# A change to a kernel

A Trainium2 kernel in raw Bass. Each change is traced through the code before it is run; then its result is given, and at the end why.

## The inputs

From the reference program:

~~~python
D_MODEL = 2048
BATCH = 1
SEQ = 256
DEPTH = 1
MIX_WIDTH = D_MODEL
HEAD_DIM = 128
DELTA_WIDTH = MIX_WIDTH // 2
N_DELTA_HEADS = DELTA_WIDTH // HEAD_DIM
DILATED_WIDTH = MIX_WIDTH - DELTA_WIDTH
N_DILATED_HEADS = DILATED_WIDTH // HEAD_DIM
DILATION_PAIRS = ((128, 1), (512, 4), (2048, 16))
N_BRANCH = 3
ATTN_BLOCK = 128
DELTA_CHUNK = 64
SHORT_CONV_WIDTH = 5
FFN_CONV_WIDTH = 3
D_FF = 5632
ROPE_THETA = 500000.0
ROT_DIM = HEAD_DIM // 4
NORM_EPS = 1e-6
NEG_INF = -1e30
PROJ_WIDTH = 4 * DELTA_WIDTH + 4 * N_DELTA_HEADS + 3 * N_BRANCH * DILATED_WIDTH
CTX_LEN = 256
GRID_W = 64
W_BRANCH = D_MODEL // 2
NA_HEADS = 16
NA_HEAD_DIM = W_BRANCH // NA_HEADS
NA_WIN_H = 8
NA_WIN_W = 16
POOL_WINDOWS = (2, 4, 8, 16)
POOL_GROUPS = len(POOL_WINDOWS)
POOL_GROUP_DIM = W_BRANCH // POOL_GROUPS
RWKV_HEAD_DIM = 64
RWKV_HEADS = W_BRANCH // RWKV_HEAD_DIM
RWKV_LORA = 64
RMS_EPS = 1e-6
LNX_EPS = 64e-5
NEG_INF_2 = -1e30
D_IN = int(sum(IN_SIZES))
def setup_inputs(seed=0):
    out = dict(first_inputs(seed))
    for name, value in second_inputs(seed + 1).items():
        if name != "x":
            out[name + "_2"] = value
    return out
def setup_inputs(seed=0):
    import zlib
    import numpy as np
    out = dict(_drawn_inputs(seed))
    spreads = {}
    factors = {'norm_mix_w': 3.861,
     'delta_norm_w': 6.03,
     'norm_ffn_w': 3.936,
     'norm_final_w': 2.72,
     'norm_g_2': 3.874,
     'b_mod_2': 3.989,
     'na_rpb_2': 200.0,
     'pool_scale_2': 17.894,
     'rw_w2_2': 8.0,
     'rw_k_k_2': 38.0,
     'rw_k_a_2': 4.713,
     'rw_lnx_g_2': 64.0,
     'rw_lnx_b_2': 200.0}
    for name, (base, spread) in spreads.items():
        noise = np.random.default_rng([zlib.crc32(name.encode()), seed]).standard_normal(out[name].shape)
        drawn = base * np.exp(spread * noise) if base else spread * noise
        out[name] = jnp.asarray(drawn.astype(out[name].dtype))
    for name, factor in factors.items():
        out[name] = (out[name] * factor).astype(out[name].dtype)
    return out
~~~

## The kernel

This version passes the check below. Parts that the changes do not touch are left out, as marked.

~~~python
import concourse.bass as bass
from concourse import mybir
import numpy as np
F32 = mybir.dt.float32
FR = mybir.dt.float32r
I32 = mybir.dt.int32
ACT = mybir.ActivationFunctionType
ALU = mybir.AluOpType
AX = mybir.AxisListType
P = 128
D = 2048
KT = D // P
T = 256
TT = T // P
HEADS = 8
DFF = 5632
FT = DFF // P
# ... lines 18 to 20 left out
NBR = 3
# ... lines 22 to 25 left out
WT = 8
class Chain:
    def __init__(self, eng, sem):
        self.eng, self.sem, self.n, self.it, self.per = eng, sem, 0, None, 0
    def enter(self, it, per):
        self.it, self.per, self.base = it, per, self.n
    def leave(self, trips):
        assert self.n - self.base == self.per, (self.sem, "per iteration", self.n - self.base)
        self.n = self.base + self.per * trips
        self.it = None
# ... lines 36 to 39 left out
def at(p, add=0, div=1, mul=1):
    k, it, per = p
    v = (k // div + add) * mul
    return v if it is None else it * (per // div * mul) + v
# ... lines 44 to 81 left out
def pool_matrices():
    s, t = np.arange(T)[:, None], np.arange(T)[None, :]
    out = np.zeros((T, 4, T), np.float32)
    for g, win in enumerate((2, 4, 8, 16)):
        lo, hi = np.maximum(t - win // 2, 0), np.minimum(t + win // 2, T)
# ... lines 87 to 92 left out
    for b, (window, dil) in enumerate(((128, 1), (512, 4), (2048, 16))):
# ... lines 94 to 98 left out
def program(nc, a, out):
    base = -(-nc.sbuf_base // 64) * 64
    sems, mem = {}, {}
    def S(name):
        if name not in sems:
            sems[name] = nc.alloc_semaphore(name)
        return sems[name]
    def place(name, kb, shape, dtype=F32):
        mem[name] = nc.alloc_sbuf_tensor_at(name, shape, dtype, offset=base + int(kb * 1024))
        return mem[name]
    cc, ncc = const_columns()
    ring = place("ring", 0, [P, 2, KT * P])
    w_hi = place("w_hi", 16, [P, 2, KT * P], FR)
    w_lo = place("w_lo", 32, [P, 2, KT * P], FR)
# ... lines 113 to 139 left out
    mixed = place("mixed", W0 + 16, [P, KT, T])
# ... lines 141 to 156 left out
    sq = place("sq", I0, [P, KT, T])
# ... lines 158 to 166 stand in the diff
        n += per * trips
    total = n
    def act_split(act, p, w=KT * P):
        s = p[0] % 2
        act.wait_ge(S(f"panel_loaded{s}"), at(p, 1, 2, 16))
        act.wait_ge(S("panel_used"), at(p, 1))
        nc.scalar.copy(w_hi[:, s, 0:w], ring[:, s, 0:w]).then_inc(S("panel_hi"), 1)
    def dve_split(dve, p, w=KT * P):
        s = p[0] % 2
        dve.wait_ge(S("panel_hi"), at(p, 1))
        nc.vector.tensor_tensor(w_lo[:, s, 0:w], ring[:, s, 0:w], w_hi[:, s, 0:w].bitcast(F32),
                                ALU.subtract).then_inc(S("panel_split"), 1)
    def ahead(p, k=2):
        return (p[0] + k, p[1], p[2])
    def tick(eng, split, p, w=KT * P):
        split(eng, ahead(p), w)
    def project(pe, p, rhs, out_ap, tiles=KT):
        s = p[0] % 2
        pe.wait_ge(S("panel_split"), at(p, 3))
        pe.wait_ge(S("proj_read"), at(p, 1))
        for k in range(tiles):
            hi, lo = w_hi[:, s, k * P:(k + 1) * P], w_lo[:, s, k * P:(k + 1) * P]
            xh, xl = rhs(k)
            nc.tensor.matmul(out_ap, hi, xh, start=k == 0, stop=False)
            nc.tensor.matmul(out_ap, hi, xl, start=False, stop=False)
            last = nc.tensor.matmul(out_ap, lo, xh, start=False, stop=k == tiles - 1)
        last.then_inc(S("panel_used"), 1)
    def project2(pe, p, rhs, bank):
# ... lines 195 to 197 left out
        for k in range(KT):
            hi, lo = w_hi[:, s, k * P:(k + 1) * P], w_lo[:, s, k * P:(k + 1) * P]
# ... lines 200 to 206 left out
    pbank = lambda p, n=T: banks[6 + p[0] % 2][:, 0:n]
    bars = {}
    def barrier(eng):
        bars[id(eng)] = bars.get(id(eng), 0) + 1
        eng.drain().then_inc(S("phase_done"), 1)
        eng.wait_ge(S("phase_done"), 4 * bars[id(eng)])
# ... lines 213 to 344 left out
                nc.gpsimd.tensor_tensor(M_[:, h], N_[:, h], bc(C("merge", l)), ALU.mult).then_inc(S("inv_pool"), 1)
    def sg_half(sg, h, add=1):
# ... lines 347 to 362 left out
        act.sem_inc(S("proj_read"), 1)
# ... lines 364 to 469 left out
    def delta_act(act, it):
        for k in range(16):
# ... lines 472 to 481 stand in the diff
                act.wait_ge(S("convolved"), at((k + 1, it, 12)))
                nc.scalar.activation(qkv[:, k, :], qkv[:, k, :], ACT.Silu).then_inc(S("silued"), 1)
        n1 = lambda k, per: at((k, it, per))
# ... lines 485 to 527 left out
    def delta_dve(dve, ch, it):
        ch(nc.vector.memset(raw[:, :, 0:2], 0.0))
        ch(nc.vector.memset(raw[:, :, T + 2:T + 4], 0.0))
        for k in range(16):
            p = (first["delta"] + k, it, 16)
            if k < 12:
# ... lines 534 to 540 stand in the diff
                                                          ALU.mult, ALU.add)
# ... lines 542 to 632 left out
                nc.gpsimd.tensor_tensor(NT[:, d], NT[:, d], bc(C("before", d)), ALU.mult).then_inc(S("nt_ready"), 1)
# ... lines 634 to 671 left out
    def hd(it, u, per, k):
        return at((u * per + k, it, 2 * per))
    def dil_pe(pe, it):
# ... lines 675 to 687 stand in the diff
                    last = nc.tensor.transpose(b4(4 + m // 4)[:, m % 4, :], VC[u][:, b, t * P:(t + 1) * P], C("ident"))
# ... lines 689 to 695 stand in the diff
                                            QK[u][:, 2 * b, q * P:(q + 1) * P], QK[u][:, 2 * b + 1, :],
                                            start=True, stop=True)
                last.then_inc(S("scored"), 1)
        def turn_p(u):
            for q in range(TT):
                pe.wait_ge(S("p_ready"), hd(it, u, 2, q + 1))
                for m in range(2 * NBR):
# ... lines 703 to 710 stand in the diff
            last.then_inc(S("dil_mixed"), 1)
        for u in range(2):
            for k in range(9):
                p = (first["dil"] + u * 9 + k, it, 18)
# ... lines 715 to 801 left out
    def whole_act(act, c, src, sem):
        act.wait_ge(S(sem), c)
        nc.scalar.copy(x_hi[:, :, :], src[:, :, :]).then_inc(S("whole_hi"), 1)
    def whole_dve(dve, n, src):
        dve.wait_ge(S("whole_hi"), n)
        nc.vector.tensor_tensor(x_lo[:, :, :], src[:, :, :], x_hi[:, :, :].bitcast(F32), ALU.subtract).then_inc(S("whole_ready"), 1)
# ... lines 808 to 811 left out
    def add_act(act, name, it):
        for k in range(2):
            p = (first[name] + k, it, 2)
            act.wait_ge(S("proj_read"), at(p, 3))
            tick(act, act_split, p)
    def add_dve(dve, name, it):
        for k in range(2):
            p = (first[name] + k, it, 2)
            dve.wait_ge(S("panel_used"), at(p, 3))
            xc = x[:, bass.ds(it * 2 + k, 1), :]
            nc.vector.tensor_tensor(xc, pbank(p).rearrange("p (a t) -> p a t", a=1), xc, ALU.add).then_inc(S("proj_read"), 1)
            tick(dve, dve_split, p)
    h_hi = place("h_hi", W0 + 16, [P, FT, T], FR)
# ... lines 825 to 842 stand in the diff
            nc.scalar.copy(h_hi[:, bass.ds(it * 2 + j, 1), :], fcv[:, j, 0:1, :]).then_inc(S("up_hi"), 1)
# ... lines 844 to 850 stand in the diff
                ch(nc.vector.tensor_scalar(fcv[:, j, g, :], fraw[:, j, g, 0:T], w(0), None, ALU.mult))
                ch(nc.vector.scalar_tensor_tensor(fcv[:, j, g, :], fraw[:, j, g, 1:1 + T], w(1), fcv[:, j, g, :],
# ... lines 853 to 858 stand in the diff
            dve.wait_ge(S("up_hi"), at((j + 1, it, 2)))
            nc.vector.tensor_tensor(h_lo[:, bass.ds(it * 2 + j, 1), :], fcv[:, j, 0:1, :],
                                    h_hi[:, bass.ds(it * 2 + j, 1), :].bitcast(F32), ALU.subtract).then_inc(S("h_ready"), 1)
    NC8, NP22 = 8, 22
    def down_pe(pe, it):
        for g in range(NC8 * FT):
# ... lines 865 to 867 left out
            if g % KT == 0:
                pe.wait_ge(S("panel_split"), at(p, 3))
            if kt == 0:
                pe.wait_ge(S("down_read"), at((c, it, NC8), 1))
            o = banks[6 + c % 2][:, 0:T]
            hi, lo = (w[:, s, (g % KT) * P:(g % KT + 1) * P] for w in (w_hi, w_lo))
# ... lines 874 to 887 left out
    def down_dve(dve, it):
        c = 0
        for k in range(NP22):
            tick(dve, dve_split, (first["down"] + k, it, NP22))
            while c < NC8 and (c + 1) * FT <= (k + 1) * KT:
                dve.wait_ge(S("down_ready"), at((c + 1, it, NC8)))
                xc = x[:, bass.ds(it * NC8 + c, 1), :]
                nc.vector.tensor_tensor(xc, banks[6 + c % 2][:, 0:T].rearrange("p (a t) -> p a t", a=1), xc,
                                        ALU.add).then_inc(S("down_read"), 1)
                c += 1
    small2 = place("small2", 87.3125, [P, 480])
    s2 = lambda at_, n: small2[:, at_:at_ + n]
# ... lines 900 to 915 stand in the diff
    m_lo = place("m_lo", 124, [P, KT, T], FR)
    xc = place("xc", 140, [P, KT, T])
# ... lines 918 to 947 stand in the diff
            last = nc.tensor.matmul(banks[0][:, 0:T], C("ones"), sq2[:, k, :], start=k == 0, stop=k == KT - 1)
        last.then_inc(S("ss_ready"), 1)
    def norm2_act(act, n, src, c, hi):
# ... lines 951 to 955 left out
        if hi is not None:
            act.wait_ge(S("modulated"), c + 1)
            nc.scalar.copy(hi[:, :, :], sq2[:, :, :]).then_inc(S("mod_hi"), 1)
    def norm2_dve(dve, ch, n, src, c, hi, lo):
        dve.wait_ge(S("ss_ready"), n)
        nc.vector.tensor_scalar(rstd2[:, :], banks[0][:, 0:T], 1.0 / D, EPS, ALU.mult, ALU.add).then_inc(S("var_ready"), 1)
# ... lines 962 to 972 left out
        nc.vector.tensor_tensor(lo[:, :, :], sq2[:, :, :], hi[:, :, :].bitcast(F32), ALU.subtract).then_inc(S("mod_split"), 1)
# ... lines 974 to 984 left out
# ... lines 985 to 997 stand in the diff
                    nc.tensor.matmul(banks[2 * h + q][:, :], NAQ[u][r, q * P:(q + 1) * P], NAK[u][r, :],
                                     start=True, stop=True).then_inc(S("n_scored"), 1)
        def turn_p(u):
            for h in range(2):
                for q in range(TT):
                    pe.wait_ge(S("np_ready"), hd(it, u, 4, 2 * h + q + 1))
                    for m in range(4):
# ... lines 1005 to 1013 stand in the diff
# ... lines 1014 to 1033 left out
    def na_act(act, it):
        def exps(u):
            for h in range(2):
                for q in range(TT):
                    act.wait_ge(S("nmax_ready"), hd(it, u, 4, 2 * h + q + 1))
# ... lines 1039 to 1041 left out
        def copy_p(u):
            for h in range(2):
                for q in range(TT):
                    act.wait_ge(S("np_turned"), hd(it, u, 4, 2 * h + q + 1))
                    nc.scalar.copy(NPT[:, h, :, q * P:(q + 1) * P], b4(2 * h + q)).then_inc(S("npt_ready"), 1)
        for u in range(2):
            for k in range(4):
# ... lines 1049 to 1055 stand in the diff
                tick(act, act_split, p)
# ... lines 1057 to 1060 left out
            act.wait_ge(S("nv_turned"), hd(it, u, 1, 1))
            nc.scalar.copy(NVT[u][:, :, :], b4(4)).then_inc(S("nvt_ready"), 1)
        exps(1)
        copy_p(1)
    def na_dve(dve, ch, it):
        def masked(u):
            for h in range(2):
                for q in range(TT):
                    c = 2 * h + q
                    dve.wait_ge(S("n_scored"), hd(it, u, 4, c + 1))
                    if h == 0 and q == 0:
                        dve.wait_ge(S("bias_ready"), hd(it, u, 1, 1))
# ... lines 1073 to 1085 left out
        def put(u):
            dve.wait_ge(S("na_mixed"), hd(it, u, 1, 1))
            dve.wait_ge(S("proj_read"), at((first["na"] + u * 4 + 3, it, 8), 3))
            nc.vector.tensor_tensor(B24[:, bass.ds(it * 2 + u, 1), :], banks[5][:, 0:T].rearrange("p (a t) -> p a t", a=1),
                                    NAG[u][:, :].rearrange("p (a t) -> p a t", a=1), ALU.mult).then_inc(S("na_out"), 1)
# ... lines 1091 to 1101 left out
        scaled(1)
# ... lines 1103 to 1109 stand in the diff
                v = NBI[u][:, h, :].rearrange("p (d c) -> p d c", d=6)
                last = nc.gpsimd.tensor_tensor(v, v, NCM[:, :].rearrange("p (a c) -> p a c", a=1).to_broadcast([P, 6, GRID]),
# ... lines 1112 to 1120 left out
    def pool_pe(pe, it):
        for k in range(4):
            p = (first["pool"] + k, it, 4)
# ... lines 1124 to 1130 stand in the diff
        last.then_inc(S("u_turned"), 1)
# ... lines 1132 to 1143 left out
    def pool_act(act, it):
        n = at((1, it, 1))
# ... lines 1146 to 1152 stand in the diff
                nc.scalar.activation(PG[:, k - 2, :], pbank(p), ACT.Silu).then_inc(S("proj_read"), 1)
            tick(act, act_split, p)
        act.wait_ge(S("u_turned"), n)
        nc.scalar.copy(PUT[:, :, :], banks[0][:, :].rearrange("p (t c) -> p t c", t=TT)).then_inc(S("utok_ready"), 1)
        act.wait_ge(S("pooled"), n)
        nc.scalar.copy(PDF[:, 0, :], banks[1][:, 0:T])
        nc.scalar.copy(PDF[:, 1, :], banks[2][:, 0:T]).then_inc(S("diff_copied"), 1)
    def pool_dve(dve, it):
# ... lines 1161 to 1163 left out
        dve.wait_ge(S("proj_read"), at((first["pool"] + 3, it, 4), 3))
        for c in range(2):
            last = nc.vector.scalar_tensor_tensor(B24[:, bass.ds(it * 2 + (WT + c), 1), :],
                                                  banks[3 + c][:, 0:T].rearrange("p (a t) -> p a t", a=1),
# ... lines 1168 to 1174 stand in the diff
    RA = place("RA", 196, [P, WT, T])
    LW = place("LW", 204, [P, 2 * T])
    def lora_pe(pe):
        p = (first["lora"], None, 0)
        project2(pe, p, rhs_lc, banks[6 + p[0] % 2])
    def lora_act(act):
        p = (first["lora"], None, 0)
        act.wait_ge(S("panel_used"), at(p, 3))
        nc.scalar.activation(LW[0:64, :], banks[6 + p[0] % 2][0:64, :], ACT.Tanh)
        nc.scalar.copy(LW[64:128, :], banks[6 + p[0] % 2][64:128, :]).then_inc(S("proj_read"), 1)
# ... lines 1185 to 1250 left out
    def rwkv_pe(pe, it):
# ... lines 1252 to 1256 left out
        for tau in range(4):
            sg = (RW + tau, it, 4)
# ... lines 1259 to 1265 stand in the diff
                    for r, b in ((slice(0, 64), 0), (slice(64, 128), 1)):
                        last = nc.tensor.matmul(b4(b)[:, 2 * d + j, :], WA[r, d, j, :], LW[r, tk:tk + P], start=True, stop=True)
            last.then_inc(S("wa_mm"), 1)
            pe.wait_ge(S("tilde_ready"), n4(1, 1))
# ... lines 1270 to 1360 left out
    def rwkv_act(act, it):
# ... lines 1362 to 1366 left out
        for tau in range(4):
            sg = (RW + tau, it, 4)
            n4 = lambda k, per: at((tau * per + k, it, 4 * per))
# ... lines 1370 to 1400 left out
    def rwkv_dve(dve, ch, it):
# ... lines 1402 to 1439 left out
        for tau in range(4):
            sg = (RW + tau, it, 4)
            n4 = lambda k, per: at((tau * per + k, it, 4 * per))
# ... lines 1443 to 1488 left out
                nc.vector.tensor_tensor(hv(rNT, h), bk(h), mk("before"), ALU.mult).then_inc(S("nt_ready"), 1)
                nc.vector.tensor_tensor(hv(AakT, h), bk(4 + h), mk("before"), ALU.mult).then_inc(S("aak_ready"), 1)
# ... lines 1491 to 1528 left out
            dve.sem_inc(S("sg_free"), 1)
# ... lines 1530 to 1546 left out
        ch(nc.vector.tensor_tensor(Y_[:, :, :], Y_[:, :, :], KDs[:, :, :], ALU.add))
# ... lines 1548 to 1603 stand in the diff
            project(pe, p, lambda t: (m_hi[:, t, :], m_lo[:, t, :]), pbank(p))
    def last_act(act, it):
        for k in range(2):
            p = (first["wout2"] + k, it, 2)
            act.wait_ge(S("proj_read"), at(p, 3))
            tick(act, act_split, p)
    def last_dve(dve, it, k0=0, more=True):
        for k in range(2):
            p = (first["wout2"] + k0 + k, it, 2)
            dve.wait_ge(S("panel_used"), at(p, 3))
# ... lines 1614 to 1617 left out
            nc.vector.scalar_tensor_tensor(xt, pbank(p).rearrange("p (a t) -> p a t", a=1), gate, xt,
                                           ALU.mult, ALU.add).then_inc(S("proj_read"), 1)
            if more:
                tick(dve, dve_split, p)
# ... lines 1622 to 1628 stand in the diff
            s = p[0] % 2
            sp.wait_ge(S("panel_split"), at(p, 1))
            sp.dma_start(ring[:, s, 0:w], panel).then_inc(S(f"panel_loaded{s}"), 16)
        def one_of(w, i):
            return w[bass.ds(i, 1), :, :].rearrange("a p c -> (a p) c")
# ... lines 1634 to 1642 stand in the diff
            else:
                with sp.Fori(0, trips) as it:
                    for k in range(per):
                        load((first[name] + k, it, per), one_of(a[src[name]], it * per + k))
    @block.tensor
    def _(pe):
        pe.sem_inc(S("panel_used"), 2)
# ... lines 1650 to 1660 left out
        with pe.Fori(0, 8) as it:
            add_pe(pe, "wout", it)
        barrier(pe)
# ... lines 1664 to 1680 stand in the diff
        barrier(pe)
# ... lines 1682 to 1696 left out
            rwkv_pe(pe, it)
# ... lines 1698 to 1706 stand in the diff
        barrier(pe)
        norm2_pe(pe, 0, 6)
    @block.scalar
    def _(act):
        act.sem_inc(S("proj_read"), 2)
# ... lines 1712 to 1721 left out
        barrier(act)
# ... lines 1723 to 1746 stand in the diff
        barrier(act)
# ... lines 1748 to 1760 left out
        with act.Fori(0, 4) as it:
# ... lines 1762 to 1768 stand in the diff
        barrier(act)
        norm2_act(act, 6, x[:, :, :], 0, None)
    @block.vector
    def _(dve):
        ch = Chain(dve, S("dve_chain"))
        dve.sem_inc(S("panel_split"), 2)
# ... lines 1775 to 1794 left out
        with dve.Fori(0, 8) as it:
            add_dve(dve, "wout", it)
        barrier(dve)
        norm_dve(dve, ch, 2, x[:, :, :], sq[:, :, :])
        gain_dve(dve, ch, 2, sq, g_ffn)
# ... lines 1800 to 1810 stand in the diff
        norm_dve(dve, ch, 3, x[:, :, :], x[:, :, :])
        dve.wait_ge(S("normed"), 3)
# ... lines 1813 to 1822 stand in the diff
        norm2_dve(dve, ch, 4, x[:, :, :], 0, x_hi, x_lo)
        dve.wait_ge(S("block2_loaded"), 32)
        norm2_dve(dve, ch, 5, xc[:, :, :], 1, k_hi, k_lo)
        barrier(dve)
        with dve.Fori(0, 4) as it:
            ch.enter(it, CHAIN["na"])
# ... lines 1829 to 1842 left out
        with dve.Fori(0, 4) as it:
            ch.enter(it, CHAIN["rwkv"])
            rwkv_dve(dve, ch, it)
            ch.leave(4)
# ... lines 1847 to 1856 stand in the diff
        barrier(dve)
        norm2_dve(dve, ch, 6, x[:, :, :], 0, None, None)
        nc.vector.tensor_tensor(sq2[:, :, :], sq2[:, :, :], wide(GF2), ALU.mult).then_inc(S("result"), 1)
# ... lines 1860 to 1866 stand in the diff
# ... lines 1867 to 1870 left out
# ... lines 1871 to 1880 stand in the diff
# ... lines 1881 to 1902 left out
# ... lines 1903 to 1909 stand in the diff
def per_channel(v):
    return np.ascontiguousarray(v.reshape(-1, P).T)
def host_arrays(i):
# ... lines 1913 to 1917 left out
    gates = np.zeros((D, P), np.float32)
# ... lines 1919 to 1947 left out
    o["w_na"] = zip4(part(0), part(1), part(2), part(3))
    u, g = part(4).reshape(4, 2, P, D), part(5).reshape(4, 2, P, D)
    o["w_pool"] = np.concatenate([u, g], 1).reshape(16, P, D)
# ... lines 1951 to 1958 stand in the diff
                         for r in range(2)], 0).reshape(P, 8, 2, 6 * GRID).transpose(1, 0, 2, 3)
# ... lines 1960 to 1963 left out
    o["w2a2"] = w2.reshape(2, P, 4, 2, P).transpose(2, 1, 0, 3, 4).reshape(4, P, 4 * P)
    tiled = lambda v: v.reshape(v.shape[0], -1, P).transpose(2, 1, 0).reshape(P, -1)
    o["small2"] = np.concatenate([
# ... lines 1967 to 1974 stand in the diff
# ... lines 1975 to 1984 left out
~~~

## The check

Each version is built for the chip and then run in the instruction-level simulator with its race detector on. The run must end, and the outputs must be finite and agree with the reference within bounds. A version can fail by a data race, a semaphore race, a deadlock, NaN or inf, wrong values, a read of memory that it has not written, or a refusal by the build. The simulator fills memory that was never written with NaN and refuses most reads of bytes that still belong to an earlier tile.

## Change 1, to the kernel above

~~~diff
--- before.py
+++ after.py
@@ -158,9 +158,9 @@
     dinv = (NT, N_, A_, AT, B2, B2T, A4, XT, M_)
     banks = [nc.alloc_psum_tensor(f"bank{i}", [P, 512], F32) for i in range(8)]
     b4 = lambda i: banks[i][:, :].rearrange("p (m c) -> p m c", m=4)
-    plan = [("gates", 1, 1), ("delta", 16, 2), ("dil", 18, 4), ("wout", 2, 8), ("up", 2, 44), ("down", 22, 2),
-            ("mod", 2, 24), ("na", 8, 4), ("pool", 4, 4), ("lora", 1, 1), ("kv", 2, 8), ("rg", 2, 8),
-            ("merge", 6, 16), ("wout2", 2, 8)]
+    plan = [("gates", 1, 1), ("delta", 16, 2), ("dil", 18, 4), ("wout", 2, 8), ("up", 6, 22), ("mod", 4, 1), ("down", 22, 2),
+            ("na", 8, 4), ("pool", 4, 4), ("lora", 1, 1), ("kv", 2, 8), ("rg", 2, 8),
+            ("merge", 18, 4), ("wout2", 2, 8)]
     first, n = {}, 0
     for name, per, trips in plan:
         first[name] = n
@@ -472,10 +472,10 @@
             p = (first["delta"] + k, it, 16)
             act.wait_ge(S("panel_used"), at(p, 3))
             if k < 12:
-                act.wait_ge(S("delta_done"), at((0, it, 1)))
+                act.wait_ge(S("delta_done"), 1 + at((0, it, 1)))
                 nc.scalar.copy(raw[:, k, 2:2 + T], pbank(p)).then_inc(S("proj_read"), 1)
             else:
-                act.wait_ge(S("delta_done"), at((0, it, 1)))
+                act.wait_ge(S("delta_done"), 1 + at((0, it, 1)))
                 nc.scalar.activation(zg[:, k - 12, :], pbank(p), ACT.Silu).then_inc(S("proj_read"), 1)
             tick(act, act_split, p)
             if k < 12:
@@ -534,7 +534,7 @@
                 dve.wait_ge(S("proj_read"), at(p, 3))
                 w = lambda j: cw_qkv[:, bass.ds(it * 60 + (k * 5 + j), 1)]
                 if k == 0:
-                    dve.wait_ge(S("delta_done"), at((0, it, 1)))
+                    dve.wait_ge(S("delta_done"), 1 + at((0, it, 1)))
                 ch(nc.vector.tensor_scalar(qkv[:, k, :], raw[:, k, 0:T], w(0), None, ALU.mult))
                 for j in range(1, 5):
                     last = nc.vector.scalar_tensor_tensor(qkv[:, k, :], raw[:, k, j:j + T], w(j), qkv[:, k, :],
@@ -675,13 +675,13 @@
         def turn(u, b):
             pe.wait_ge(S("proj_read"), at((first["dil"] + u * 9 + 3 * b + 1, it, 18), 3))
             pe.wait_ge(S("roped"), hd(it, u, 3, b))
-            pe.wait_ge(S("vtok_ready"), hd(it, u, 1, 0))
+            pe.wait_ge(S("vtok_ready"), 1 + hd(it, u, 1, 0))
             nc.tensor.matmul(banks[5][0:64, :], C("turn", 0, 64)[0:32, :], QK[u][0:32, 2 * b:2 * b + 2, :],
                              start=True, stop=True).then_inc(S("turned"), 1)
         def v_rows(u):
             pe.wait_ge(S("proj_read"), at((first["dil"] + u * 9 + 8, it, 18), 3))
             pe.wait_ge(S("roped"), hd(it, u, 3, 3))
-            pe.wait_ge(S("dil_out"), hd(it, u, 1, 0))
+            pe.wait_ge(S("dil_out"), 1 + hd(it, u, 1, 0))
             for b in range(NBR):
                 for t in range(TT):
                     m = 2 * b + t
@@ -689,7 +689,7 @@
             last.then_inc(S("v_turned"), 1)
         def scores(u):
             pe.wait_ge(S("roped"), hd(it, u, 3, 3))
-            pe.wait_ge(S("pt_ready"), hd(it, u, 2, 0))
+            pe.wait_ge(S("pt_ready"), 1 + hd(it, u, 2, 0))
             for q in range(TT):
                 for b in range(NBR):
                     last = nc.tensor.matmul(banks[2 * q + b // 2][:, (b % 2) * T:(b % 2 + 1) * T],
@@ -703,8 +703,8 @@
                     last = nc.tensor.transpose(b4(2 * q + m // 4)[:, m % 4, :], Sc[u][:, q, m * P:(m + 1) * P], C("ident"))
                 last.then_inc(S("p_turned"), 1)
         def mix(u):
-            pe.wait_ge(S("pt_ready"), hd(it, u, 2, 2))
-            pe.wait_ge(S("vtok_ready"), hd(it, u, 1, 1))
+            pe.wait_ge(S("pt_ready"), 1 + hd(it, u, 2, 2))
+            pe.wait_ge(S("vtok_ready"), 1 + hd(it, u, 1, 1))
             for m in range(2 * NBR):
                 last = nc.tensor.matmul(banks[4][:, 0:T], VT[u][:, m // 2, m % 2, :], PT[u][:, m, :],
                                         start=m == 0, stop=m == 2 * NBR - 1)
@@ -825,18 +825,42 @@
     h_lo = place("h_lo", W0 + 60, [P, FT, T], FR)
     fraw = place("fraw", W0 + 104, [P, 2, 2, T + 2])
     fcv = place("fcv", W0 + 108.25, [P, 2, 2, T])
+    cond_in = place("cond_in", 204.5, [P, 2 * KT])
+    CC = cond_in[:, :].rearrange("p (k c) -> p k c", c=2)
+    c_hi = place("c_hi", 204.75, [P, KT, 2], FR)
+    c_lo = place("c_lo", 205, [P, KT, 2], FR)
+    MOD = place("MOD", 206.5, [P, 3 * KT, 2])
+    UP = (0, 1, 3, 4)
+    def cond_act(act):
+        act.wait_ge(S("cond_loaded"), 16)
+        nc.scalar.activation(CC, CC, ACT.Silu).then_inc(S("cond"), 1)
+        act.wait_ge(S("cond"), 1)
+        nc.scalar.copy(c_hi[:, :, :], CC).then_inc(S("cond"), 1)
+    def cond_dve(dve):
+        dve.wait_ge(S("cond"), 2)
+        nc.vector.tensor_tensor(c_lo[:, :, :], CC, c_hi[:, :, :].bitcast(F32), ALU.subtract).then_inc(S("cond_split"), 1)
+    def mod_pe(pe, p):
+        project(pe, p, lambda t: (c_hi[:, t, :], c_lo[:, t, :]), pbank(p, 2))
+    def mod_act(act, p, row):
+        act.wait_ge(S("panel_used"), at(p, 3))
+        nc.scalar.copy(MOD[:, row, :], pbank(p, 2).rearrange("p (a c) -> p a c", a=1)).then_inc(S("proj_read"), 1)
+        tick(act, act_split, p)
     def up_pe(pe, it):
-        for k in range(4):
-            p = (first["up"] + k, it, 4)
-            project(pe, p, rhs_x, pbank(p))
+        for k in range(6):
+            p = (first["up"] + k, it, 6)
+            if k in UP:
+                project(pe, p, rhs_x, pbank(p))
+            else:
+                mod_pe(pe, p)
     def up_act(act, it):
         for j in range(2):
             for g in range(2):
-                p = (first["up"] + 2 * j + g, it, 4)
+                p = (first["up"] + UP[2 * j + g], it, 6)
                 act.wait_ge(S("panel_used"), at(p, 3))
-                act.wait_ge(S("h_ready"), at((j, it, 2)))
+                act.wait_ge(S("h_ready"), 1 + at((j, it, 2)))
                 nc.scalar.copy(fraw[:, j, g, 1:1 + T], pbank(p)).then_inc(S("proj_read"), 1)
                 tick(act, act_split, p)
+            mod_act(act, (first["up"] + UP[2 * j + 1] + 1, it, 6), bass.ds(it * 2 + j, 1))
             act.wait_ge(S("up_conv"), at((2 * j + 1, it, 4)))
             nc.scalar.activation(fcv[:, j, 0, :], fcv[:, j, 0, :], ACT.Silu).then_inc(S("up_silu"), 1)
             act.wait_ge(S("up_prod"), at((j + 1, it, 2)))
@@ -844,7 +868,7 @@
     def up_dve(dve, ch, it):
         for j in range(2):
             for g in range(2):
-                p = (first["up"] + 2 * j + g, it, 4)
+                p = (first["up"] + UP[2 * j + g], it, 6)
                 tick(dve, dve_split, p)
                 dve.wait_ge(S("proj_read"), at(p, 3))
                 w = lambda c: cw_ffn[:, bass.ds(it * 12 + (j * 6 + g * 3 + c), 1)]
@@ -853,6 +877,7 @@
                                                   ALU.mult, ALU.add))
                 nc.vector.scalar_tensor_tensor(fcv[:, j, g, :], fraw[:, j, g, 2:2 + T], w(2), fcv[:, j, g, :],
                                                ALU.mult, ALU.add).then_inc(S("up_conv"), 1)
+            tick(dve, dve_split, (first["up"] + UP[2 * j + 1] + 1, it, 6))
             dve.wait_ge(S("up_silu"), at((j + 1, it, 2)))
             dve.wait_ge(S("up_conv"), at((2 * j + 2, it, 4)))
             nc.vector.tensor_tensor(fcv[:, j, 0, :], fcv[:, j, 0, :], fcv[:, j, 1, :], ALU.mult).then_inc(S("up_prod"), 1)
@@ -900,16 +925,12 @@
     G2, BM, GF2, PSC = s2(0, 16), s2(16, 48), s2(64, 16), s2(80, 8)
     MU, W0P, A0P = s2(88, 24), s2(112, 16), s2(128, 16)
     KKP, KAP, RKP, LGP, LBP = (s2(144 + 8 * k, 8) for k in range(5))
-    CC = s2(184, 32).rearrange("p (k c) -> p k c", c=2)
-    MOD = s2(216, 96).rearrange("p (k c) -> p k c", c=2)
     GSC = s2(312, 32).rearrange("p (c k) -> p c k", c=2)
     MUI, MUH = s2(344, 24), s2(368, 24)
     KAI = s2(392, 8)
     NST = s2(400, 24)
     ELc = s2(424, 8).rearrange("p (d j c) -> p d j c", d=2, j=2)
     PAR = s2(440, 32)
-    c_hi = place("c_hi", 91, [P, KT, 2], FR)
-    c_lo = place("c_lo", 91.25, [P, KT, 2], FR)
     k_hi = place("k_hi", 108, [P, KT, T], FR)
     k_lo = place("k_lo", 124, [P, KT, T], FR)
     m_hi = place("m_hi", 108, [P, KT, T], FR)
@@ -918,30 +939,6 @@
     B24 = place("B24", 140, [P, 3 * WT, T])
     sq2 = place("sq2", 168, [P, KT, T])
     rstd2 = place("rstd2", 184, [P, T])
-    def cond_act(act):
-        act.wait_ge(S("block2_loaded"), 32)
-        nc.scalar.activation(CC, CC, ACT.Silu).then_inc(S("cond"), 1)
-        act.wait_ge(S("cond"), 1)
-        nc.scalar.copy(c_hi[:, :, :], CC).then_inc(S("cond"), 1)
-    def cond_dve(dve):
-        dve.wait_ge(S("cond"), 2)
-        nc.vector.tensor_tensor(c_lo[:, :, :], CC, c_hi[:, :, :].bitcast(F32), ALU.subtract).then_inc(S("cond_split"), 1)
-    def mod_pe(pe, it):
-        for k in range(2):
-            p = (first["mod"] + k, it, 2)
-            project(pe, p, lambda t: (c_hi[:, t, :], c_lo[:, t, :]), pbank(p, 2))
-    def mod_act(act, it):
-        for k in range(2):
-            p = (first["mod"] + k, it, 2)
-            act.wait_ge(S("proj_read"), at(p, 3))
-            tick(act, act_split, p)
-    def mod_dve(dve, it):
-        for k in range(2):
-            p = (first["mod"] + k, it, 2)
-            dve.wait_ge(S("panel_used"), at(p, 3))
-            nc.vector.tensor_scalar(MOD[:, bass.ds(it * 2 + k, 1), :], pbank(p, 2).rearrange("p (a c) -> p a c", a=1),
-                                    BM[:, bass.ds(it * 2 + k, 1)], None, ALU.add).then_inc(S("proj_read"), 1)
-            tick(dve, dve_split, p)
     def norm2_pe(pe, c, src_sem_count):
         pe.wait_ge(S("sq_ready"), src_sem_count)
         for k in range(KT):
@@ -985,13 +982,13 @@
     def na_pe(pe, it):
         def v_rows(u):
             pe.wait_ge(S("proj_read"), at((first["na"] + u * 4 + 2, it, 8), 3))
-            pe.wait_ge(S("nvt_ready"), hd(it, u, 1, 0))
+            pe.wait_ge(S("nvt_ready"), 1 + hd(it, u, 1, 0))
             for t in range(4):
                 last = nc.tensor.transpose(b4(4)[:, t, :], NAV[u][:, t * P:(t + 1) * P], C("ident"))
             last.then_inc(S("nv_turned"), 1)
         def scores(u):
             pe.wait_ge(S("proj_read"), at((first["na"] + u * 4 + 2, it, 8), 3))
-            pe.wait_ge(S("npt_ready"), hd(it, u, 4, 0))
+            pe.wait_ge(S("npt_ready"), 1 + hd(it, u, 4, 0))
             for h in range(2):
                 for q in range(TT):
                     r = slice(64 * h, 64 * h + 64)
@@ -1005,9 +1002,9 @@
                         last = nc.tensor.transpose(b4(2 * h + q)[:, m, :], NSc[:, h, q, m * P:(m + 1) * P], C("ident"))
                     last.then_inc(S("np_turned"), 1)
         def mix(u):
-            pe.wait_ge(S("npt_ready"), hd(it, u, 4, 4))
-            pe.wait_ge(S("nvt_ready"), hd(it, u, 1, 1))
-            pe.wait_ge(S("na_out"), hd(it, u, 1, 0))
+            pe.wait_ge(S("npt_ready"), 1 + hd(it, u, 4, 4))
+            pe.wait_ge(S("nvt_ready"), 1 + hd(it, u, 1, 1))
+            pe.wait_ge(S("na_out"), 1 + hd(it, u, 1, 0))
             for h in range(2):
                 for m in range(4):
                     last = nc.tensor.matmul(banks[5][64 * h:64 * h + 64, 0:T], NVT[u][:, m, 64 * h:64 * h + 64],
@@ -1049,7 +1046,7 @@
                 p = (first["na"] + u * 4 + k, it, 8)
                 act.wait_ge(S("panel_used"), at(p, 3))
                 if k == 3:
-                    act.wait_ge(S("na_out"), at((u, it, 2)))
+                    act.wait_ge(S("na_out"), 1 + at((u, it, 2)))
                     nc.scalar.activation(NAG[u][:, :], pbank(p), ACT.Silu).then_inc(S("proj_read"), 1)
                 else:
                     nc.scalar.copy((NAQ, NAK, NAV)[k][u][:, :], pbank(p, (T, 2 * T, 2 * T)[k])).then_inc(S("proj_read"), 1)
@@ -1103,7 +1100,7 @@
         put(1)
     def na_pool(pool, it):
         for u in range(2):
-            pool.wait_ge(S("na_out"), at((0, it, 2)))
+            pool.wait_ge(S("na_out"), 1 + at((0, it, 2)))
             pool.dma_start(NBI[u][:, :, :], a["rpb"][bass.ds(it * 2 + u, 1), :, :, :].rearrange("a p h c -> (a p) h c")).then_inc(S(f"bias_loaded{u}"), 16)
             pool.wait_ge(S(f"bias_loaded{u}"), at((1, it, 1), 0, 1, 16))
             for h in range(2):
@@ -1124,7 +1121,7 @@
             project(pe, p, rhs_x, pbank(p))
         n = at((1, it, 1))
         pe.wait_ge(S("proj_read"), at((first["pool"] + 1, it, 4), 3))
-        pe.wait_ge(S("pool_out"), at((0, it, 1)))
+        pe.wait_ge(S("pool_out"), 1 + at((0, it, 1)))
         for c in range(2):
             for t in range(TT):
                 last = nc.tensor.transpose(banks[0][:, t * T + c * P:t * T + (c + 1) * P], PU[:, c, t * P:(t + 1) * P], C("ident"))
@@ -1146,7 +1143,7 @@
         for k in range(4):
             p = (first["pool"] + k, it, 4)
             act.wait_ge(S("panel_used"), at(p, 3))
-            act.wait_ge(S("pool_out"), at((0, it, 1)))
+            act.wait_ge(S("pool_out"), 1 + at((0, it, 1)))
             if k < 2:
                 nc.scalar.copy(PU[:, k, :], pbank(p)).then_inc(S("proj_read"), 1)
             else:
@@ -1168,7 +1165,7 @@
                                                   PSC[:, bass.ds(it * 2 + c, 1)], PG[:, c:c + 1, :], ALU.mult, ALU.mult)
         last.then_inc(S("pool_out"), 1)
     def pool_pool(pool, it):
-        pool.wait_ge(S("pool_out"), at((0, it, 1)))
+        pool.wait_ge(S("pool_out"), 1 + at((0, it, 1)))
         nc.gpsimd.tensor_copy(PW[:, :, :].rearrange("p (a t) c -> p a t c", a=1), PWA[:, bass.ds(it, 1), :, :]).then_inc(S("pw_ready"), 1)
     KA = place("KA", 164, [P, WT, 2 * T])
     VA = place("VA", 180, [P, WT, 2 * T])
@@ -1259,7 +1256,7 @@
             n4 = lambda k, per: at((tau * per + k, it, 4 * per))
             pe.wait_ge(S("wa_ready"), at((1, it, 1), mul=16))
             pe.wait_ge(S("r_features"), n(1, 1))
-            pe.wait_ge(S("sg_free"), n4(0, 1))
+            pe.wait_ge(S("sg_free"), 1 + n4(0, 1))
             for d in range(2):
                 for j in range(2):
                     tk = r_tok(d, tau)
@@ -1548,56 +1545,73 @@
         g = B24[:, bass.ds(it * 2 + 2 * WT, 2), :]
         nc.vector.tensor_tensor(g, g, Y_[:, :, :], ALU.mult).then_inc(S("rwkv_done"), 1)
     def rwkv_pool(pool, it):
-        pool.wait_ge(S("rwkv_done"), at((0, it, 1)))
+        pool.wait_ge(S("rwkv_done"), 1 + at((0, it, 1)))
         pool.dma_start(WA[:, :, :, :], a["w2a2"][bass.ds(it, 1), :, :].rearrange("a p (d j c) -> (a p) d j c", d=2, j=2)).then_inc(S("wa_ready"), 16)
         for tau in range(4):
             inv_pool(pool, (RW + tau, it, 4), rinv)
     b_hi = place("b_hi", 164, [P, 3 * WT, T], FR)
     b_lo = place("b_lo", 140, [P, 3 * WT, T], FR)
-    GL = place("GL", 188, [P, 3, T])
-    MG = place("MG", 191, [P, 1, T])
-    MT_ = place("MT_", 192, [P, 1, T])
+    GL = place("GL", 188, [P, 2, 2, T])
+    MG = place("MG", 192, [P, 2, T])
+    MT_ = place("MT_", 194, [P, 2, T])
+    wbank = lambda p: banks[6 + p[0] % 2][:, :].rearrange("p (o t) -> p o t", o=2)
+    def branch_pe(pe, p, b):
+        s = p[0] % 2
+        pe.wait_ge(S("panel_split"), at(p, 3))
+        pe.wait_ge(S("proj_read"), at(p, 1))
+        for o in range(2):
+            for k in range(WT):
+                c = (o * WT + k) * P
+                hi, lo = w_hi[:, s, c:c + P], w_lo[:, s, c:c + P]
+                xh, xl = b_hi[:, b * WT + k, :], b_lo[:, b * WT + k, :]
+                nc.tensor.matmul(wbank(p)[:, o, :], hi, xh, start=k == 0, stop=False)
+                nc.tensor.matmul(wbank(p)[:, o, :], hi, xl, start=False, stop=False)
+                last = nc.tensor.matmul(wbank(p)[:, o, :], lo, xh, start=False, stop=k == WT - 1)
+        last.then_inc(S("panel_used"), 1)
     def merge_pe(pe, it):
-        for b in range(NBR):
-            p = (first["merge"] + 2 * b, it, 6)
-            project(pe, p, rhs_x, pbank(p))
-            p = (first["merge"] + 2 * b + 1, it, 6)
-            project(pe, p, lambda k: (b_hi[:, b * WT + k, :], b_lo[:, b * WT + k, :]), pbank(p), WT)
+        for k in range(18):
+            p = (first["merge"] + k, it, 18)
+            if k % 3 < 2:
+                project(pe, p, rhs_x, pbank(p))
+            else:
+                branch_pe(pe, p, k // 3 % NBR)
     def merge_act(act, it):
-        for k in range(6):
-            p = (first["merge"] + k, it, 6)
-            w = (KT if k % 2 == 0 or k == 5 else WT) * P
-            if k % 2 == 0:
+        for k in range(18):
+            p = (first["merge"] + k, it, 18)
+            step_ = k // 3
+            if k % 3 < 2:
                 act.wait_ge(S("panel_used"), at(p, 3))
-                act.wait_ge(S("merge_step"), at((k // 2, it, 3)))
-                nc.scalar.activation(GL[:, k // 2, :], pbank(p), ACT.Sigmoid).then_inc(S("proj_read"), 1)
+                if k % 3 == 0:
+                    act.wait_ge(S("merge_step"), 1 + at((step_, it, 6)))
+                nc.scalar.activation(GL[:, step_ % 2, k % 3, :], pbank(p), ACT.Sigmoid).then_inc(S("proj_read"), 1)
+                tick(act, act_split, p)
             else:
+                tick(act, act_split, p)
                 act.wait_ge(S("proj_read"), at(p, 3))
-            tick(act, act_split, p, w)
-        act.wait_ge(S("merge_step"), at((3, it, 3)))
-        nc.scalar.copy(m_hi[:, bass.ds(it, 1), :], MG[:, :, :]).then_inc(S("merge_hi"), 1)
+            if k % 9 == 8:
+                act.wait_ge(S("merge_step"), 2 + at((step_ + 1, it, 6)))
+                nc.scalar.copy(m_hi[:, bass.ds(it * 4 + k // 9 * 2, 2), :], MG[:, :, :]).then_inc(S("merge_hi"), 1)
     def merge_dve(dve, ch, it):
-        for k in range(6):
-            p = (first["merge"] + k, it, 6)
-            w = (KT if k % 2 == 0 or k == 5 else WT) * P
-            if k % 2 == 1:
+        for k in range(18):
+            p = (first["merge"] + k, it, 18)
+            if k % 3 == 2:
                 dve.wait_ge(S("panel_used"), at(p, 3))
                 dve.wait_ge(S("proj_read"), at(p, 2))
-                g = GL[:, k // 2:k // 2 + 1, :]
-                ps = pbank(p).rearrange("p (a t) -> p a t", a=1)
-                if k == 1:
-                    nc.vector.tensor_tensor(MG[:, :, :], ps, g, ALU.mult).then_inc(S("proj_read"), 1)
-                    dve.wait_ge(S("proj_read"), at(p, 3))
-                else:
-                    nc.vector.tensor_tensor(MT_[:, :, :], ps, g, ALU.mult).then_inc(S("proj_read"), 1)
-                    dve.wait_ge(S("proj_read"), at(p, 3))
+                g = GL[:, k // 3 % 2]
+                o = MG if k % 9 == 2 else MT_
+                nc.vector.tensor_tensor(o[:, :, :], wbank(p), g, ALU.mult).then_inc(S("proj_read"), 1)
+                dve.wait_ge(S("proj_read"), at(p, 3))
+                if k % 9 > 2:
                     ch(nc.vector.tensor_tensor(MG[:, :, :], MG[:, :, :], MT_[:, :, :], ALU.add))
                 dve.sem_inc(S("merge_step"), 1)
-            tick(dve, dve_split, p, w)
-        dve.wait_ge(S("merge_hi"), at((1, it, 1)))
-        nc.vector.tensor_tensor(m_lo[:, bass.ds(it, 1), :], MG[:, :, :], m_hi[:, bass.ds(it, 1), :].bitcast(F32),
-                                ALU.subtract).then_inc(S("merge_lo"), 1)
-        dve.wait_ge(S("merge_lo"), at((1, it, 1)))
+            tick(dve, dve_split, p)
+            if k % 9 == 8:
+                n = at((k // 9 + 1, it, 2))
+                ds = bass.ds(it * 4 + k // 9 * 2, 2)
+                dve.wait_ge(S("merge_hi"), n)
+                nc.vector.tensor_tensor(m_lo[:, ds, :], MG[:, :, :], m_hi[:, ds, :].bitcast(F32),
+                                        ALU.subtract).then_inc(S("merge_lo"), 1)
+                dve.wait_ge(S("merge_lo"), n)
     def last_pe(pe, it, k0=0):
         for k in range(2):
             p = (first["wout2"] + k0 + k, it, 2)
@@ -1622,7 +1636,7 @@
     block_cm = nc.Block()
     block = block_cm.__enter__()
     src = {"gates": "w_gates", "delta": "w_delta", "dil": "w_dil", "wout": "w_out", "up": "w_up", "down": "w_down",
-           "mod": "w_mod", "na": "w_na", "pool": "w_pool", "lora": "w_lora", "kv": "w_kv", "rg": "w_rg", "wout2": "w_out2"}
+           "na": "w_na", "pool": "w_pool", "lora": "w_lora", "kv": "w_kv", "rg": "w_rg", "wout2": "w_out2"}
     @block.sync
     def _(sp):
         def load(p, panel, w=KT * P):
@@ -1634,9 +1648,17 @@
         for name, per, trips in plan:
             if name == "merge":
                 with sp.Fori(0, trips) as it:
-                    for b in range(NBR):
-                        load((first[name] + 2 * b, it, per), one_of(a["w_logit"], it * NBR + b))
-                        load((first[name] + 2 * b + 1, it, per), one_of(a["w_branch"], it * NBR + b), WT * P)
+                    for k in range(per):
+                        w, i = (a["w_logit"], it * 12 + k // 3 * 2 + k % 3) if k % 3 < 2 else (a["w_branch"], it * 6 + k // 3)
+                        load((first[name] + k, it, per), one_of(w, i))
+            elif name == "up":
+                with sp.Fori(0, trips) as it:
+                    for k in range(per):
+                        w, i = (a["w_up"], it * 4 + UP.index(k)) if k in UP else (a["w_mod"], it * 2 + k // 3)
+                        load((first[name] + k, it, per), one_of(w, i))
+            elif name == "mod":
+                for k in range(per):
+                    load((first[name] + k, None, 0), a["w_mod"][3 * KT - per + k, :, :])
             elif trips == 1:
                 for k in range(per):
                     load((first[name] + k, None, 0), a[src[name]][k, :, :])
@@ -1664,17 +1686,16 @@
         norm_pe(pe, 2)
         pe.wait_ge(S("xsplit"), 2)
         barrier(pe)
+        pe.wait_ge(S("cond_split"), 1)
         with pe.Fori(0, 22) as it:
             up_pe(pe, it)
-        pe.wait_ge(S("h_ready"), FT)
+        for k in range(4):
+            mod_pe(pe, (first["mod"] + k, None, 0))
+        pe.wait_ge(S("h_ready"), 1 + FT)
         with pe.Fori(0, 2) as it:
             down_pe(pe, it)
         barrier(pe)
         norm_pe(pe, 3)
-        barrier(pe)
-        pe.wait_ge(S("cond_split"), 1)
-        with pe.Fori(0, 24) as it:
-            mod_pe(pe, it)
         barrier(pe)
         norm2_pe(pe, 0, 4)
         norm2_pe(pe, 1, 5)
@@ -1698,9 +1719,9 @@
         barrier(pe)
         pe.wait_ge(S("spilled"), 96)
         pe.wait_ge(S("whole_ready"), 2)
-        with pe.Fori(0, 16) as it:
+        with pe.Fori(0, 4) as it:
             merge_pe(pe, it)
-        pe.wait_ge(S("merge_lo"), KT)
+        pe.wait_ge(S("merge_lo"), KT // 2)
         with pe.Fori(0, 7) as it:
             last_pe(pe, it)
         last_pe(pe, None, 14)
@@ -1723,24 +1744,25 @@
         angles_act(act)
         with act.Fori(0, 4) as it:
             dil_act(act, it)
-        whole_act(act, HEADS, mixed, "dil_out")
+        whole_act(act, 1 + HEADS, mixed, "dil_out")
         with act.Fori(0, 8) as it:
             add_act(act, "wout", it)
         barrier(act)
         norm_act(act, 2, x[:, :, :])
         gain_act(act, 2, sq, g_ffn)
         barrier(act)
+        cond_act(act)
         with act.Fori(0, 22) as it:
             up_act(act, it)
+        for k in range(4):
+            mod_act(act, (first["mod"] + k, None, 0), slice(3 * KT - 4 + k, 3 * KT - 3 + k))
+        act.wait_ge(S("proj_read"), first["down"] + 2)
+        act.sem_inc(S("down_read"), 2)
         act.sem_inc(S("proj_read"), 2 * NP22)
         with act.Fori(0, 2) as it:
             down_act(act, it)
         barrier(act)
         norm_act(act, 3, x[:, :, :])
-        barrier(act)
-        cond_act(act)
-        with act.Fori(0, 24) as it:
-            mod_act(act, it)
         barrier(act)
         norm2_act(act, 4, x[:, :, :], 0, x_hi)
         norm2_act(act, 5, xc[:, :, :], 1, k_hi)
@@ -1762,7 +1784,7 @@
             rwkv_act(act, it)
         barrier(act)
         nc.scalar.copy(b_hi[:, :, :], B24[:, :, :]).then_inc(S("whole_hi"), 1)
-        with act.Fori(0, 16) as it:
+        with act.Fori(0, 4) as it:
             merge_act(act, it)
         with act.Fori(0, 7) as it:
             last_act(act, it)
@@ -1800,11 +1822,13 @@
         barrier(dve)
         ch(nc.vector.memset(fraw[:, :, :, 0:1], 0.0))
         ch(nc.vector.memset(fraw[:, :, :, T + 1:T + 2], 0.0))
+        cond_dve(dve)
         with dve.Fori(0, 22) as it:
             ch.enter(it, CHAIN["up"])
             up_dve(dve, ch, it)
             ch.leave(22)
-        dve.sem_inc(S("down_read"), 2)
+        for k in range(4):
+            tick(dve, dve_split, (first["mod"] + k, None, 0))
         with dve.Fori(0, 2) as it:
             down_dve(dve, it)
         barrier(dve)
@@ -1813,10 +1837,8 @@
         wide = lambda g: g.rearrange("p (k a) -> p k a", a=1).to_broadcast([P, KT, T])
         ch(nc.vector.tensor_tensor(x[:, :, :], x[:, :, :], wide(g_fin), ALU.mult))
         barrier(dve)
-        cond_dve(dve)
-        with dve.Fori(0, 24) as it:
-            mod_dve(dve, it)
-        dve.wait_ge(S("proj_read"), first["na"] + 2)
+        dve.wait_ge(S("block2_loaded"), 32)
+        ch(nc.vector.tensor_tensor(MOD[:, :, :], MOD[:, :, :], BM.rearrange("p (k a) -> p k a", a=1).to_broadcast([P, 3 * KT, 2]), ALU.add))
         for c in range(2):
             ch(nc.vector.scalar_tensor_tensor(GSC[:, c], MOD[:, KT:2 * KT, c], 1.0, G2, ALU.add, ALU.mult))
         barrier(dve)
@@ -1847,10 +1869,11 @@
         barrier(dve)
         dve.wait_ge(S("whole_hi"), 2)
         nc.vector.tensor_tensor(b_lo[:, :, :], B24[:, :, :], b_hi[:, :, :].bitcast(F32), ALU.subtract).then_inc(S("whole_ready"), 1)
-        with dve.Fori(0, 16) as it:
+        dve.sem_inc(S("merge_step"), 2)
+        with dve.Fori(0, 4) as it:
             ch.enter(it, CHAIN["merge"])
             merge_dve(dve, ch, it)
-            ch.leave(16)
+            ch.leave(4)
         with dve.Fori(0, 7) as it:
             last_dve(dve, it)
         last_dve(dve, None, 14, False)
@@ -1860,7 +1883,11 @@
     @block.gpsimd
     def _(pool):
         load_first(pool)
+        for name in ("delta_done", "h_ready", "na_out", "pool_out", "sg_free", "rwkv_done",
+                     "dil_out", "vtok_ready", "pt_ready", "nvt_ready", "npt_ready"):
+            pool.sem_inc(S(name), 1)
         pool.dma_start(x[:, :, :], a["x"]).then_inc(S("x_loaded"), 16)
+        pool.dma_start(cond_in[:, :], a["cond"]).then_inc(S("cond_loaded"), 16)
         barrier(pool)
         with pool.Fori(0, 2) as it:
             delta_pool(pool, it)
@@ -1871,10 +1898,9 @@
         barrier(pool)
         barrier(pool)
         barrier(pool)
-        pool.dma_start(small2[:, 0:216], a["small2"]).then_inc(S("block2_loaded"), 16)
+        pool.dma_start(small2[:, 0:184], a["small2"]).then_inc(S("block2_loaded"), 16)
         pool.dma_start(xc[:, :, :], a["ctx"]).then_inc(S("block2_loaded"), 16)
         pool.wait_ge(S("block2_loaded"), 32)
-        barrier(pool)
         barrier(pool)
         pool.dma_start(NCM[:, :], a["near"]).then_inc(S("tables_loaded"), 16)
         pool.wait_ge(S("tables_loaded"), 16)
@@ -1903,7 +1929,7 @@
         pool.dma_start(out, sq2[:, :, :]).then_inc(S("stored"), 16)
         pool.wait_ge(S("stored"), 16)
     block_cm.__exit__(None, None, None)
-CHAIN = {"delta": 64, "dil": 18, "up": 8, "na": 24, "rwkv": 68, "merge": 2}
+CHAIN = {"delta": 64, "dil": 18, "up": 8, "na": 24, "rwkv": 68, "merge": 4}
 def panels(w):
     k, c = w.shape
     return np.ascontiguousarray(w.reshape(k // P, P, c // P, P).transpose(2, 1, 0, 3)).reshape(c // P, P, k)
@@ -1951,8 +1977,9 @@
     o["w_rg"] = zip4(part(6), part(9))
     o["w_kv"] = zip4(part(7), part(8))
     o["w_lora"] = w[10 * WT:10 * WT + 1]
-    o["w_logit"] = w[10 * WT + 1:].reshape(NBR, KT, P, D).transpose(1, 0, 2, 3).reshape(-1, P, D)
-    o["w_branch"] = np.stack([panels(i["w_branch_2"][0, b]) for b in range(NBR)], 1).reshape(-1, P, WT * P)
+    o["w_logit"] = w[10 * WT + 1:].reshape(NBR, KT // 2, 2, P, D).transpose(1, 0, 2, 3, 4).reshape(-1, P, D)
+    q = np.stack([panels(i["w_branch_2"][0, b]) for b in range(NBR)], 0).reshape(NBR, KT // 2, 2, P, WT * P)
+    o["w_branch"] = q.transpose(1, 0, 3, 2, 4).reshape(-1, P, D)
     o["w_out2"] = panels(i["w_out_2"][0])
     rpb = np.pad(i["na_rpb_2"][0], ((0, 0), (0, 0), (GRID - WIN, GRID - WIN)))
     o["rpb"] = np.stack([np.stack([rpb[:, 5 - r:11 - r, GRID - 1 - c:2 * GRID - 1 - c] for c in range(GRID)], 0)
@@ -1967,8 +1994,8 @@
         per_channel(i["norm_g_2"][0]), per_channel(i["b_mod_2"][0]), per_channel(i["final_g_2"]),
         per_channel(i["pool_scale_2"][0]), tiled(i["rw_mu_2"][0]), tiled(i["rw_w0_2"][0]), tiled(i["rw_a0_2"][0]),
         per_channel(i["rw_k_k_2"][0]), per_channel(i["rw_k_a_2"][0]), per_channel(i["rw_r_k_2"][0].reshape(-1)),
-        per_channel(i["rw_lnx_g_2"][0]), per_channel(i["rw_lnx_b_2"][0]),
-        tiled(np.stack([i["c_2"][0], i["c_ctx_2"]]))], 1)
+        per_channel(i["rw_lnx_g_2"][0]), per_channel(i["rw_lnx_b_2"][0])], 1)
+    o["cond"] = tiled(np.stack([i["c_2"][0], i["c_ctx_2"]]))
     return {k: np.ascontiguousarray(v) for k, v in o.items()}
 def kernel(**inputs):
     import concourse.bacc as bacc
~~~

### Trace

1. Hunks in order.
- `plan`: up 6×22, new mod 4×1 before down, merge 18×4.
- delta, dil, up, na, pool, rwkv hunks: `1 +` on waits for `delta_done`, `vtok_ready`, `dil_out`, `pt_ready`, `nvt_ready`, `npt_ready`, `na_out`, `pool_out`, `sg_free`, `rwkv_done`, `h_ready`.
- up hunk: `cond_in`, `c_hi`, `c_lo`, `MOD` at 204.5 to 206.9 KB; mod panels interleaved as k = 2 and 5.
- small2 hunks: `CC`, `MOD`, old `c_hi`/`c_lo` and old mod functions removed.
- merge hunk: `GL`, `MG`, `MT_` widened, `branch_pe`, banks 6/7 at full width, `merge_step` biased by 2.
- sync: panel loads for merge, up, mod.
- tensor, scalar, vector, gpsimd programs: mod loops removed, `down_read` seed moved to scalar, bias add on vector, barriers removed in places.
- host: `w_logit`, `w_branch`, `small2`, `cond`; `CHAIN["merge"]` is 4.

2. Panel numbering. The new firsts are gates 0, delta 1, dil 33, wout 105, up 121, mod 253, down 257, na 301, pool 333, lora 349, kv 350, rg 366, merge 382, wout2 454. Looped periods 6 and 18 are even, so `p[0] % 2` is stable over trips. The numbering is consistent.

3. Do the new loads pick the right panels? In up, trip 0 loads w_up 0, 1, w_mod 0, w_up 2, 3, w_mod 1. Trip 21 loads w_up 84..87 and w_mod 42, 43. The mod tail loads `3 * KT - per + k`, 44..47. `mod_act` writes rows `it * 2 + j`, then 44..47. All 48 rows of `MOD` are written once.

4. Merge indices: logit `it * 12 + k // 3 * 2 + k % 3`. Trip 0, k = 9 gives 6; the host order (pair, branch, o) puts pair 1, branch 0, o 0 at 6. Trip 3, k = 16 gives 36 + 10 + 1 = 47, the last of 48. Branch is `it * 6 + k // 3`, last 23 of 24. Host transpose `(1, 0, 3, 2, 4)` gives (pair, branch, P, o, 1024), and `branch_pe` reads column `(o * WT + k) * P`. They agree.

5. Merge counts. `merge_step` is seeded with 2. Step 0 waits 1, step 1 waits 2, step 2 waits 3, so `GL` slot 0 is reused after step 0 is done. At k = 8 scalar waits 2 + 3 = 5, which is the third step's increment. Trip 3 ends at 26 = 2 + 24. `MG` at the next pair is rewritten after vector waits `merge_lo`; `m_hi` came before. Chain adds per trip: k = 5, 8, 14, 17, which is 4. `merge_lo` totals 8 = `KT // 2`. `wbank` is 512 fp32, one bank, and the two halves are sequential groups, so the second `start` clearing the bank's bits harms nothing: the Trainium skill's PSUM page says that bits, not data, are cleared. `GL` 188..192, `MG` 192..194 and `MT_` 194..196 do not overlap one another.

6. Up phase counts. Scalar handles panels 0, 1, 2 of a trip, then waits `up_conv` 1; vector issues its convolutions after ticks 0 and 1. Vector's tick for panel 2 needs `panel_hi` for panel 4, which scalar issues after `mod_act`, with no wait on that vector tick. PE's panel 3 needs the split from tick 1. No cycle appears. `h_ready` seeded with 1 gives 45 after 44 blocks, and PE waits `1 + FT`, 45. `cond_act` waits `cond_loaded` 16, `cond_dve` waits `cond` 2, PE waits `cond_split` 1.

7. The `down_read` seed: scalar waits `proj_read` 259, which is 2 + 257 panels read, then increments by 2. That orders down's first bank writes behind the last mod reads. Good.

8. Memory. `LW` spans 204..206, over `cond_in`, `c_hi`, `c_lo`, which are dead by lora. `MOD` at 206.5 is past it. What delta, dil and others hold near 204.5 or 206.5 is in left-out lines. The seeds of the eleven semaphores come before the gpsimd program's first printed barrier; other waits on those names may stand in left-out lines.

9. Barriers, counted by engine. `barrier` increments `phase_done` once and waits `4 * bars[id(eng)]`, so all four engines must have the same count. Call B the barrier after down.
- PE before: B, `norm_pe(pe, 3)`, C, mod, D, `norm2_pe`. After: B, norm, one barrier, `norm2_pe`. One removed.
- Scalar before: B, `norm_act`, C, cond and mod, D, `norm2_act`. After: one removed, C only.
- gpsimd before: `wait_ge(S("block2_loaded"), 32)`, two barriers, then the `near` DMA. After: one barrier. One removed.
- Vector: hunk `-1813,10 +1837,8` has as context `barrier(dve)` after the `g_fin` multiply, then removed cond/mod lines, added bias lines, the GSC loop and again a context `barrier(dve)`. Removed barrier lines: none.

10. Does another hunk remove a vector barrier? The up/down hunk removes only `dve.sem_inc(S("down_read"), 2)` and keeps its `barrier(dve)`. The merge hunk on vector keeps its barrier, and no other hunk touches one. PE, scalar and gpsimd have no added barrier. So vector has one too many, given that the passing version had equal counts.

11. What follows? Let C be number b. All four pass C with 4b. Vector adds biases, computes GSC and reaches its second barrier: `phase_done` becomes 4b + 1 and it waits for 4b + 4. For that PE, scalar and gpsimd must each arrive at their barrier b + 1, which on scalar stands behind `norm2_act(act, 4, x[:, :, :], 0, x_hi)`.

12. Can scalar get there? With `hi` not None it executes `act.wait_ge(S("modulated"), c + 1)`, that is 1. The incrementing line is left out of `norm2_dve`'s middle, but the modulated `sq2` depends on the rstd, and `var_ready` is incremented by vector's `tensor_scalar` in `norm2_dve`, behind vector's extra barrier. PE, gpsimd and vector can bring the count to 4b + 3 at most. Scalar waits for vector's norm, and vector waits for scalar's barrier. Neither moves, on any schedule.

13. Weighing. Merge and up arithmetic close. The unseen placements near 204.5 KB stay an open but weaker risk. The unmatched vector barrier is certain and stops the run before block 2's first norm, well before outputs exist. The forecast is a deadlock.

Verdict before the run: it deadlocks (chance of passing: 4 in 100).

### Result

The version deadlocked.

~~~text
DeadlockException: Deadlock detected!
simulate(): machine quiescent with 45 timeline(s) still parked — deadlock:
  core 0 I-11004: parked on SemWait { wait: SyncWait { sync_type: semaphore, id: 204, ant_name: Some("var_ready"), wait_mode: sem_ge_imm, wait_value: Some(4), wait_reg: None }, receive_overhead_ns: 8 }
  core 0 I-13781: parked on SemWait { wait: SyncWait { sync_type: semaphore, id: 111, ant_name: Some("phase_done"), wait_mode: sem_ge_imm, wait_value: Some(28), wait_reg: None }, receive_overhead_ns: 11 }
  core 0 I-15680: parked on SemWait { wait: SyncWait { sync_type: semaphore, id: 111, ant_name: Some("phase_done"), wait_mode: sem_ge_imm, wait_value: Some(28), wait_reg: None }, receive_overhead_ns: 8 }
  core 0 I-15971: parked on SemWait { wait: SyncWait { sync_type: semaphore, id: 102, ant_name: Some("panel_split"), wait_mode: sem_ge_reg, wait_value: None, wait_reg: Some("SP_tmp_893") }, receive_overhead_ns: 0 }
  core 0 I-5871: parked on SemWait { wait: SyncWait { sync_type: semaphore, id: 105, ant_name: Some("sq_ready"), wait_mode: sem_ge_imm, wait_value: Some(5), wait_reg: None }, receive_overhead_ns: 29 }
[cut]
~~~

## Trying a fix

Steps 9 to 12 found it. The wait for `var_ready` 4 is scalar's, `sq_ready` 5 is PE's, and the two for `phase_done` 28 are vector's and, likely, gpsimd's. With the other three engines left as they are, vector must lose one barrier; dropping the one before the bias add leaves `MOD` and `GSC` behind a shared barrier.

~~~diff
--- before.py
+++ after.py
@@ -1837,5 +1837,4 @@
         wide = lambda g: g.rearrange("p (k a) -> p k a", a=1).to_broadcast([P, KT, T])
         ch(nc.vector.tensor_tensor(x[:, :, :], x[:, :, :], wide(g_fin), ALU.mult))
-        barrier(dve)
         dve.wait_ge(S("block2_loaded"), 32)
         ch(nc.vector.tensor_tensor(MOD[:, :, :], MOD[:, :, :], BM.rearrange("p (k a) -> p k a", a=1).to_broadcast([P, 3 * KT, 2]), ALU.add))
~~~

All four engines now have one barrier between the final norm of block 1 and `norm2`. Vector's bias add waits for `block2_loaded` 32, which gpsimd's loads raise without needing that barrier, and scalar's writes of `MOD` lie before the barrier after down. New risk: `GSC` is written one barrier earlier. Larger risk: left-out tiles near 206.5 KB in block 2, and left-out waits on the seeded semaphores, none of which this run reached. Chance of passing: 77 in 100.

The patched version deadlocked.

~~~text
DeadlockException: Deadlock detected!
simulate(): machine quiescent with 14 timeline(s) still parked — deadlock:
  The program has branches, so an instruction said to be still to come may never run.
  Core 0: ACT is stuck at I-11002 (Activation, kernel.py:950): phase_done (Sem111) is 23 and must be >= 24. PL I-15676 (Drain, just before kernel.py:1904) would add 1, but comes 2 instructions after I-15673, where PL is stuck; 28 more instructions would add to it.
  Core 0: PE is stuck at I-5853 (Event
~~~

### A second try, on top of the first

The first try's diagnosis of one barrier too many on vector holds, but the wrong one was dropped. Step 11's order shows why the choice matters. The count 23 fits three engines having arrived for 24: ACT, likely PE, and PL, whose stuck instruction is likely the `small2` DMA two places before its next drain. That load follows gpsimd's sixth barrier, while vector now waits for `block2_loaded` 32 before its own sixth. Each waits for the other. The message is cut at PE and shows no DVE line. A repair that leaves the other three engines as they are must let vector pass the barrier after the `g_fin` multiply before it waits for the load, and must still reach `norm2_dve` without a further barrier. So that barrier returns, and the one after the `GSC` loop goes. No printed place has the same slip.

~~~diff
--- before.py
+++ after.py
@@ -1837,9 +1837,9 @@
         wide = lambda g: g.rearrange("p (k a) -> p k a", a=1).to_broadcast([P, KT, T])
         ch(nc.vector.tensor_tensor(x[:, :, :], x[:, :, :], wide(g_fin), ALU.mult))
+        barrier(dve)
         dve.wait_ge(S("block2_loaded"), 32)
         ch(nc.vector.tensor_tensor(MOD[:, :, :], MOD[:, :, :], BM.rearrange("p (k a) -> p k a", a=1).to_broadcast([P, 3 * KT, 2]), ALU.add))
         for c in range(2):
             ch(nc.vector.scalar_tensor_tensor(GSC[:, c], MOD[:, KT:2 * KT, c], 1.0, G2, ALU.add, ALU.mult))
-        barrier(dve)
         norm2_dve(dve, ch, 4, x[:, :, :], 0, x_hi, x_lo)
         dve.wait_ge(S("block2_loaded"), 32)
~~~

The sixth barrier now needs nothing from the loads, and vector's seventh comes after both `norm2_dve` calls, so the cycle is gone. Scalar reads `xc` only after `modulated` 1, which vector raises after its wait for `block2_loaded`, so the read is ordered though scalar has no wait of its own. From the bias add on, `MOD` and `GSC` are likely used by vector alone. Left-out tiles near 206.5 KB and the untried merge remain the main risk. Chance of passing: 77 in 100.

The patched version passed the check.

The run confirms the count and the cycle, in the simulator (the patched version was not run on a chip). The patch cures the fault and gives up nothing. The first try's "without needing that barrier" was false: three `barrier(pool)` calls are printed right before the `small2` load. Gpsimd's one barrier after that load waits, by the first message, most likely for 28, so the last of the three is its sixth. Its "none of which this run reached" is false too: the run had passed the seeded waits of delta, dil and up. That vector raises `modulated` rests on a left-out line.

## Why change 1 failed

The rule is in the code of `barrier`: each call adds one and the wait is for `4 * bars[id(eng)]`, so all four engines need the same number of calls. Before the change, each engine had a barrier on either side of the mod phase, and the counts matched.

The second run adds a rule about place. The removed call must be the one after the `GSC` loop: the barrier before the bias add lets gpsimd start the load that vector waits for.

A chip would hang too (not run): the hang page of the Trainium skill names unsatisfiable semaphore waits as a cause of hangs.

The trace in hindsight. The forecast was right. Steps 9 to 11 decided it.

Step 12 reads as if scalar reached the `modulated` wait; it likely parks earlier, on `var_ready` 4, in a left-out line. The cycle is the same. Step 13 says that the run stops "before block 2's first norm"; it stops inside that norm, since the `sq_ready` 5 wait shows tensor already past `norm2_pe(pe, 0, 4)`.

The patched version differs from the failing one only by the `barrier(dve)` after the `GSC` loop, so its pass settles step 8's placements and seeds and the arithmetic of steps 3 to 7 for the simulator.

To carry over. When a change deletes a phase shared by engines whose barrier waits for four times a per-engine count, tally the removed and kept barrier calls for each engine, context lines included. Then check which of the surplus calls another engine's load depends on before removing one.
